# A change to a kernel

A Trainium2 kernel in Tile. Each change is traced through the code before it is run; then its result is given, and at the end why.

## The inputs

From the reference program:

~~~python
D_MODEL = 2048
BATCH = 1
SEQ = 256
DEPTH = 1
MEM_LEN = 256
D_MIX = 2 * D_MODEL
GM_WIDTH = D_MODEL // 2 * 2 // 2 * 2 // 2
GM_WIDTH = D_MIX // 2
GM_GROUPS = 4
GM_CHUNK = 128
SSM_WIDTH = D_MIX - GM_WIDTH
SSM_HEADDIM = 64
SSM_HEADS = SSM_WIDTH // SSM_HEADDIM
SSM_GROUPS = 8
SSM_STATE = 128
SSM_CONV = 4
SSM_CHUNK = 128
SSM_CONV_CH = SSM_WIDTH + 2 * SSM_GROUPS * SSM_STATE
IN_COLS = 2 * GM_WIDTH + SSM_WIDTH + SSM_CONV_CH + SSM_HEADS
XA_HEADS = 4
XA_HEADDIM = D_MODEL // XA_HEADS
D_FF = 5632
EPS = 1e-6
kernel_name = "hybrid_gmlp_ssd_macaron_memxattn"
_drawn_inputs = setup_inputs
def setup_inputs(seed: int = 0) -> dict:
    key = jax.random.key(seed)
    ks = jax.random.split(key, 32)
    f32 = jnp.float32
    def nrm(k, shape, scale):
        return jax.random.normal(k, shape, f32) * scale
    def gain(k, shape):
        return 1.0 + 0.1 * jax.random.normal(k, shape, f32)
    L = DEPTH
    dt0 = jnp.exp(jax.random.uniform(ks[12], (L, SSM_HEADS), f32) * (np.log(0.1) - np.log(0.001)) + np.log(0.001))
    dt_bias = dt0 + jnp.log(-jnp.expm1(-dt0))
    return {
        "x": nrm(ks[0], (BATCH, SEQ, D_MODEL), 1.0),
        "mem": nrm(ks[1], (BATCH, MEM_LEN, D_MODEL), 1.0),
        "ffn1_norm": gain(ks[2], (L, D_MODEL)),
        "ffn1_w_gu": nrm(ks[3], (L, D_MODEL, 2 * D_FF), D_MODEL ** -0.5),
        "ffn1_w_down": nrm(ks[4], (L, D_FF, D_MODEL), D_FF ** -0.5),
        "mix_norm": gain(ks[5], (L, D_MODEL)),
        "w_in": nrm(ks[6], (L, D_MODEL, IN_COLS), D_MODEL ** -0.5),
        "gm_v_norm": gain(ks[7], (L, GM_WIDTH)),
        "gm_w_s": nrm(ks[8], (L, GM_GROUPS, GM_CHUNK, GM_CHUNK), GM_CHUNK ** -0.5),
        "gm_b_s": gain(ks[9], (L, GM_GROUPS, GM_CHUNK)),
        "ssm_conv_w": nrm(ks[10], (L, SSM_CONV, SSM_CONV_CH), SSM_CONV ** -0.5),
        "ssm_conv_b": nrm(ks[11], (L, SSM_CONV_CH), 0.02),
        "ssm_dt_bias": dt_bias,
        "ssm_a_log": jnp.log(jax.random.uniform(ks[13], (L, SSM_HEADS), f32, 1.0, 16.0)),
        "ssm_d": gain(ks[14], (L, SSM_HEADS)),
        "ssm_norm": gain(ks[15], (L, SSM_WIDTH)),
        "w_out": nrm(ks[16], (L, D_MIX, D_MODEL), D_MIX ** -0.5),
        "xa_norm": gain(ks[17], (L, D_MODEL)),
        "mem_norm": gain(ks[18], (L, D_MODEL)),
        "xa_w_q": nrm(ks[19], (L, D_MODEL, D_MODEL), D_MODEL ** -0.5),
        "xa_w_kv": nrm(ks[20], (L, D_MODEL, 2 * D_MODEL), D_MODEL ** -0.5),
        "xa_w_o": nrm(ks[21], (L, D_MODEL, D_MODEL), D_MODEL ** -0.5),
        "ffn2_norm": gain(ks[22], (L, D_MODEL)),
        "ffn2_w_gu": nrm(ks[23], (L, D_MODEL, 2 * D_FF), D_MODEL ** -0.5),
        "ffn2_w_down": nrm(ks[24], (L, D_FF, D_MODEL), D_FF ** -0.5),
        "final_norm": gain(ks[25], (D_MODEL,)),
    }
def setup_inputs(seed=0):
    import zlib
    import numpy as np
    out = dict(_drawn_inputs(seed))
    spreads = {}
    factors = {'ssm_conv_b': 3.972, 'xa_norm': 7.312, 'mem_norm': 5.096, 'ffn2_norm': 6.719}
    for name, (base, spread) in spreads.items():
        noise = np.random.default_rng([zlib.crc32(name.encode()), seed]).standard_normal(out[name].shape)
        drawn = base * np.exp(spread * noise) if base else spread * noise
        out[name] = __import__('jax').numpy.asarray(drawn.astype(out[name].dtype))
    for name, factor in factors.items():
        out[name] = (out[name] * factor).astype(out[name].dtype)
    return out
~~~

## The kernel

This version passes the check below. Parts that the changes do not touch are left out, as marked.

~~~python
from contextlib import ExitStack
import concourse.bass as bass
import concourse.tile as tile
from concourse import mybir
from concourse.masks import make_identity
from concourse._compat import with_exitstack
F32 = mybir.dt.float32
F32R = mybir.dt.float32r
AF = mybir.ActivationFunctionType
ALU = mybir.AluOpType
AX = mybir.AxisListType
PSUM = bass.MemoryType.PSUM
DRAM = bass.MemoryType.DRAM
P = 128
D = 2048
S = 256
NT = S // P
DFF = 5632
GM = 2048
SSM = 2048
# ... lines 21 to 25 left out
XH = 4
XD = D // XH
EPS = 1e-6
BIG = 3.0e38
NC = 512
KG = 4
KP = 2
LOG1P_TERMS = 9
C_FFN1, C_MIX, C_SSM, C_XA, C_MEM, C_FFN2 = (16 * i for i in range(6))
# ... lines 35 to 39 left out
def hybrid_layer(ctx: ExitStack, tc: tile.TileContext, x, mem, w_gu1, w_dn1, w_in, w_s, w_out,
# ... lines 41 to 43 left out
    wraw = ctx.enter_context(tc.tile_pool(name="wraw", bufs=3))
    whigh = ctx.enter_context(tc.tile_pool(name="whigh", bufs=3))
    wlow = ctx.enter_context(tc.tile_pool(name="wlow", bufs=2))
    wsum = ctx.enter_context(tc.tile_pool(name="wsum", bufs=1))
    wshigh = ctx.enter_context(tc.tile_pool(name="wshigh", bufs=1))
    wslow = ctx.enter_context(tc.tile_pool(name="wslow", bufs=1))
    big = ctx.enter_context(tc.tile_pool(name="big", bufs=12))
    tmp = ctx.enter_context(tc.tile_pool(name="tmp", bufs=6))
    small = ctx.enter_context(tc.tile_pool(name="small", bufs=2))
    mm = ctx.enter_context(tc.tile_pool(name="mm", bufs=8, space=PSUM))
    dram = ctx.enter_context(tc.tile_pool(name="dram", bufs=1, space=DRAM))
    steps, put_off = [0], []
    def pe(ins):
        return tc.keep_in_program_order(ins)
    def matmul(out, lhsT, rhs, start=False, stop=False):
        return pe(nc.tensor.matmul(out, lhsT=lhsT, rhs=rhs, start=start, stop=stop))
    def transpose(out, in_, identity):
        return pe(nc.tensor.transpose(out=out, in_=in_, identity=identity))
    def later(fn, by=1):
        put_off.append((steps[0] + by, len(put_off), fn))
# ... lines 64 to 69 left out
    def slot(shape, dtype, name):
        return big.tile(shape, dtype, name=name, tag="slot")
    def half_k(dtype, name):
        return tmp.tile([P, NC], dtype, name=name, tag="t2k")
    def side(name):
# ... lines 75 to 82 stand in the diff
    rowb = const.tile([P, 3, HEADS], F32, name="rowb")
    nc.gpsimd.dma_start(out=rowb, in_=rows.rearrange("(o r) h -> o r h", o=1).broadcast_to([P, 3, HEADS]))
    ident = const.tile([P, P], F32, name="ident")
    make_identity(nc, ident)
    ones = const.tile([P, P], F32, name="ones")
# ... lines 88 to 91 left out
    nc.gpsimd.tensor_tensor(out=pair, in0=ident[:2 * HEADS, :HEADS], in1=ident[:2 * HEADS, HEADS:2 * HEADS], op=ALU.add)
    PLAIN = {(0, 0): 0, (0, 1): 1, (1, 0): 2, (1, 1): 3}
    FOR_SUMS = {(0, 0): 0, (1, 0): 1, (1, 1): 2, (0, 1): 3}
    def load(w, r0, cs, at, fine=False):
        raw = wraw.tile([P, 2 * KP, NC], F32, name="raw")
        rows = w[r0:r0 + KP * P, :]
        if at is PLAIN and cs[1] == cs[0] + NC:
            nc.sync.dma_start(out=raw.rearrange("p (k j) n -> p k j n", j=2), in_=rows[:, cs[0]:cs[0] + 2 * NC].rearrange(
                "(k p) (j n) -> p k j n", p=P, j=2))
            return raw
        if fine:
            for (k, j), b in at.items():
                nc.sync.dma_start(out=raw[:, b, :], in_=rows[k * P:(k + 1) * P, cs[j]:cs[j] + NC])
            return raw
        for j, c in enumerate(cs):
            b, e = at[0, j], at[1, j]
            src = rows[:, c:c + NC]
            if e > b:
                nc.sync.dma_start(out=raw[:, b:e + 1:e - b, :], in_=src.rearrange("(k p) n -> p k n", p=P))
                continue
# ... lines 112 to 117 stand in the diff
        return t
    def low(pool, x, hi, n):
        t = pool.tile([P, 2 * KP, NC], F32R, name="lo")
        nc.vector.tensor_tensor(out=t[:, :n], in0=x[:, :n], in1=hi[:, :n].bitcast(F32), op=ALU.subtract)
        return t
    def split(raw, fine=False):
        if not fine:
            hi = high(whigh, raw, 2 * KP)
            return hi, low(wlow, raw, hi, 2 * KP)
        hi = whigh.tile([P, 2 * KP, NC], F32R, name="hi")
        lo = wlow.tile([P, 2 * KP, NC], F32R, name="lo")
        for b in range(2 * KP):
            nc.scalar.copy(out=hi[:, b], in_=raw[:, b])
            nc.vector.tensor_tensor(out=lo[:, b], in0=raw[:, b], in1=hi[:, b].bitcast(F32), op=ALU.subtract)
        return hi, lo
    def split_sums(raw):
        t = wsum.tile([P, 4, NC], F32, name="sum")
        nc.vector.tensor_tensor(out=t[:, 0:2], in0=raw[:, 0:3:2], in1=raw[:, 3:4].broadcast_to([P, 2, NC]), op=ALU.add)
        nc.vector.tensor_tensor(out=t[:, 2], in0=t[:, 0], in1=raw[:, 2], op=ALU.add)
        nc.vector.tensor_tensor(out=t[:, 3], in0=t[:, 2], in1=raw[:, 1], op=ALU.add)
        hi = high(whigh, raw, 3)
        lo = low(wlow, raw, hi, 3)
# ... lines 140 to 142 left out
    ready = {}
    def proj_tok(w, r0, xts, cs, evac, kts=D // P):
        n = kts // KP
        ps = {}
        for i in range(n):
            hi, lo = split(load(w, r0 + i * KP * P, cs, PLAIN))
            order = [(t, k) for k in range(KP) for t in range(NT)]
            if i in (0, n - 1):
                order.sort()
            for t, k in order:
                if t not in ps:
                    ps[t] = [side("acc") for _ in range(2)]
                kt = i * KP + k
                xt = xts[kt // KG][:, kt % KG, :]
                xh, xl = xt[:, t * P:(t + 1) * P], xt[:, S + t * P:S + (t + 1) * P]
                first, last = kt == 0, kt == n * KP - 1
                for j in range(2):
                    matmul(ps[t][j], xh, hi[:, 2 * k + j], start=first)
                    matmul(ps[t][j], xh, lo[:, 2 * k + j])
                for j in range(2):
                    matmul(ps[t][j], xl, hi[:, 2 * k + j], stop=last)
# ... lines 164 to 173 stand in the diff
        s_at = [m for m, i in enumerate(order) if kinds[i] == "S"]
        c_at = [m for m, i in enumerate(order) if kinds[i] == "C"]
        banks = {}
        def product(name, pairs, stop):
            start = name not in banks
            if start:
                banks[name] = side("acc")
            seq = [x for ah, al, bh, bl in pairs for x in ((ah, bh), (ah, bl), (al, bh))]
            for m, (a, b) in enumerate(seq):
                matmul(banks[name], a, b, start=start and m == 0, stop=stop and m == len(seq) - 1)
        for m, i in enumerate(order):
            end = m == n - 1
            key = (id(w), r0, i, cs)
            sums = kinds[i] == "S"
            raw = ready.pop(key) if key in ready else load(w, r0 + i * KP * P, cs, FOR_SUMS if sums else PLAIN)
            if sums:
                parts = split_sums(raw)
                x = xps[i]
                names = ["m1", "m2", "m3", "m6", "m5", "m7", "m4"]
                if m == s_at[-1]:
                    names = ["m1", "m6", "m5", "m7", "m2", "m3", "m4"]
                for name in names:
                    f, b = {**SOWN, **SHARED}[name]
                    product(name, [(x[:, 0, f], x[:, 1, f], *parts[b])],
                            m == s_at[-1] if name in SHARED else end)
# ... lines 199 to 216 stand in the diff
                    if a == len(turns) // 2 - 1:
                        step(shut=s_at[0] <= m < s_at[-1], of=0.5)
                step(shut=s_at[0] - 1 < m < s_at[-1], of=0.5)
                continue
            step(shut=s_at[0] - 1 < m < s_at[-1])
    def proj_feat(w, xts, n0):
        ps = [side("acc").rearrange("p (c s) -> p c s", c=2) for _ in range(2)]
        for i in range(D // P // (2 * KP)):
            raw = wraw.tile([P, 2 * KP, NC], F32, name="raw")
            nc.sync.dma_start(out=raw, in_=w[2 * i * KP * P:2 * (i + 1) * KP * P, n0:n0 + NC].rearrange(
                "(k p) n -> p k n", p=P))
# ... lines 228 to 241 stand in the diff
        junk = half_k(F32, "junk")
        nc.scalar.activation(junk, src, AF.Square, accum_out=ss)
    def rstd_of(ss, name):
        n = ss.shape[1]
        r = small.tile([P, n], F32, name=f"rstd_{name}", bufs=1)
        ms = small.tile([P, n], F32, name="ms")
        nc.vector.tensor_reduce(out=ms, in_=ss, axis=AX.X, op=ALU.add)
        nc.vector.tensor_scalar(out=ms, in0=ms, scalar1=1.0 / D, scalar2=EPS, op0=ALU.mult, op1=ALU.add)
        nc.gpsimd.tensor_tensor(out=r, in0=ms, in1=neghalf[:, :n], op=ALU.pow)
        return r
    def to_operand(srcs, dst, q, c0=None, of=None):
        of = q if of is None else of
        ps = side("tpose").rearrange("p (k s) -> p k s", k=2)
        for k in range(2):
            for t in range(NT):
                transpose(out=ps[:, k, t * P:(t + 1) * P],
                          in_=srcs[t][:, (of + k) * P:(of + k + 1) * P], identity=ident)
        if c0 is None:
            hi = nc.scalar.copy(out=dst[:, q:q + 2, :S], in_=ps)
            lo = nc.vector.tensor_tensor(out=dst[:, q:q + 2, S:], in0=ps,
                                         in1=dst[:, q:q + 2, :S].bitcast(F32), op=ALU.subtract)
        else:
            for k in range(2):
                sc = col[:, c0 + of + k:c0 + of + k + 1]
                hi = nc.scalar.activation(dst[:, q + k, :S], ps[:, k, :], AF.Copy, scale=sc)
                lo = nc.vector.scalar_tensor_tensor(out=dst[:, q + k, S:], in0=ps[:, k, :], scalar=sc,
                                                    in1=dst[:, q + k, :S].bitcast(F32),
                                                    op0=ALU.mult, op1=ALU.subtract)
        return hi.ins, lo.ins
    def operand_later(srcs, to, name, c0=None, by=1):
        def half(q):
            if q == 0:
                to.append(slot([P, KG, 2 * S], F32R, name))
            return to_operand(srcs, to[at], q, c0)
        at = len(to) + sum(1 for o in owed if o is to)
        owed.append(to)
        def first():
            owed.remove(to)
            assert len(to) == at
            half(0)
            later(lambda: half(2), by=0)
# ... lines 283 to 318 stand in the diff
                                             op=ALU.subtract)
            return hi.ins, lo.ins
        def later(self, srcs, c0=None, by=1):
            for q in (0, 2):
                later(lambda q=q: self.add(srcs, q, c0), by)
    class Normed:
        def __init__(self, name, c0, kinds=None):
            self.name, self.c0 = name, c0
            self.xts = [] if kinds is None else Pieces(kinds, f"xp_{name}")
            self.ss = small.tile([P, NT, 4], F32, name=f"ss_{name}", bufs=1)
        def chunk(self, n, by=1):
            srcs = [h[n][:, t, :] for t in range(NT)]
            if isinstance(self.xts, Pieces):
                for i in (2 * n, 2 * n + 1):
                    later(lambda i=i: self.xts.put(i, srcs, i % 2 * KP, self.c0 + n * KG),
                          {4: 1, 6: 1.5, 5: 2.5, 7: 3}.get(i, by))
                later(lambda: self.stats(n), 3)
            else:
                operand_later(srcs, self.xts, f"xt_{self.name}{n}", self.c0 + n * KG, by)
                self.stats(n)
        def stats(self, n):
            for t in range(NT):
# ... lines 341 to 379 stand in the diff
                        total(g, ps, g, ALU.subtract if t else ALU.add)
                        nc.scalar.activation(g, g, AF.Silu, scale=nrm.rstd[:, t:t + 1])
                        return
                    total(u, ps, u)
                    nc.vector.scalar_tensor_tensor(out=g, in0=u, scalar=nrm.rstd[:, t:t + 1], in1=g,
                                                   op0=ALU.mult, op1=ALU.mult)
                    gs.append(g)
                if c == 0:
                    proj_sum(w_gu, 0, nrm.xts, FIRST_KINDS, (c * NC, DFF + c * NC), mid, evac, FIRST, fine)
# ... lines 389 to 429 stand in the diff
        n1.xts.put(i, [h[n][:, t, :] for t in range(NT)], q, n1.c0 + n * KG)
    idle = const.tile([P, S], F32, name="idle")
    nc.vector.memset(idle, 0.0)
    def keep_busy(n):
# ... lines 434 to 448 stand in the diff
    rstd_b, upper, lim = misc[:, 1536:1792], misc[:, 1792:1920], misc[:, 1920:2048]
    misc2 = wshigh.tile([P, 4, NC], F32, name="hi").rearrange("p a n -> p (a n)")
    nc.gpsimd.memset(upper, 1.0)
    nc.gpsimd.affine_select(out=upper, in_=upper, pattern=[[1, P]], compare_op=ALU.is_ge, fill=0.0,
                            base=0, channel_multiplier=-1)
# ... lines 454 to 456 left out
    U0, V0, Z0, X0, B0, DT0 = 0, GM, 2 * GM, 2 * GM + SSM, 2 * GM + 2 * SSM, 2 * GM + 2 * SSM + 2048
    rstd = nx.rstd
    def spread_rstd():
        rb_ps = side("rb")
        for t in range(NT):
            diag = half_k(F32, "diag")
            nc.vector.tensor_scalar(out=diag[:, :P], in0=ident, scalar1=rstd[:, t:t + 1], scalar2=None, op0=ALU.mult)
            matmul(rb_ps[:, t * P:(t + 1) * P], ones, diag[:, :P], start=True, stop=True)
        nc.scalar.copy(out=rstd_b, in_=rb_ps[:, :S])
    later(spread_rstd, by=3)
# ... lines 467 to 470 left out
    turn = [0]
# ... lines 472 to 484 left out
    raw_dt = wraw.tile([P, KG, NC], F32, name="raw")
# ... lines 486 to 488 left out
        wd = whigh.tile([P, 2 * KP, NC], F32R, name="hi").rearrange("p a n -> p (a n)")[:, :2 * NC]
        wd = wd.rearrange("p (k h) -> p k h", h=2 * HEADS)
        nc.scalar.copy(out=wd[:, :, :HEADS], in_=raw_dt)
# ... lines 492 to 497 left out
        nc.scalar.copy(out=dtf[:2 * HEADS, :], in_=pdt[:2 * HEADS, :])
# ... lines 499 to 512 left out
        nc.scalar.activation(ex, ex, AF.Exp, scale=-1.0)
# ... lines 514 to 553 left out
        ps = side("tpose")
# ... lines 555 to 557 left out
    for c in range(4):
        ps = proj_feat(w_in, nx.xts, B0 + c * NC)
        if c == 0:
            later(raw_dts)
        dst = bt if c < 2 else ctr
# ... lines 563 to 577 left out
        ps = proj_feat(w_in, nx.xts, X0 + c * NC)
# ... lines 579 to 610 left out
    def scan_apply(t, j):
        dec, xdt = scan["dec"], scan["xdt"]
        for q in range(2):
            yp = side("yp").rearrange("p (h d) -> p h d", d=HD)
            for i in range(8):
                hh = q * 8 + i
# ... lines 617 to 648 left out
        ps = side("tpose")
        for g in range(4):
            transpose(out=ps[:, g * P:(g + 1) * P], in_=wsr[:, g, :], identity=ident)
        nc.scalar.copy(out=wst, in_=ps.rearrange("p (g t) -> p g t", g=4))
        nc.gpsimd.affine_select(out=wst, in_=wst, pattern=[[0, 4], [1, P]], compare_op=ALU.is_ge, fill=0.0,
                                base=0, channel_multiplier=-1)
    later(gate_weights, by=2)
    v = [slot([P, 4, NC], F32, f"v{t}") for t in range(NT)]
    ss_v = small.tile([P, NT, 4], F32, name="ss_v", bufs=1)
    for i, (by, to) in enumerate(((3, 7), (7, 10), (13, 17), (17, 21))):
        later(lambda i=i: scan_start(i // 2, i % 2), by=by)
        later(lambda i=i: scan_apply(i // 2, i % 2), by=to)
    for c in (0, 2):
        def evac(t, ps):
            for j in range(2):
                nc.scalar.activation(v[t][:, c + j, :], ps[j], AF.Gelu_apprx_tanh, scale=rstd[:, t:t + 1])
                sum_sq(ss_v[:, t, c + j:c + j + 1], v[t][:, c + j, :])
        proj_tok(w_in, 0, nx.xts, (V0 + c * NC, V0 + (c + 1) * NC), evac)
    wss = []
    def mixed_weights():
        rstd_v = rstd_of(ss_v, "v")
        for t in range(NT):
            w1 = half_k(F32, "wss").rearrange("p (g t) -> p g t", g=4)
            nc.vector.tensor_scalar(out=w1, in0=wst, scalar1=rstd_v[:, t:t + 1], scalar2=None, op0=ALU.mult)
            wss.append(w1)
    def make_mixed(g):
        wn = half_k(F32, "wn")
        nc.gpsimd.dma_start(out=wn, in_=gm_vn[:, g * NC:(g + 1) * NC].broadcast_to([P, NC]))
        for t in range(NT):
            mx = side("mixed")
            matmul(mx, wss[t][:, g, :], v[t][:, g, :], start=True, stop=True)
            nc.vector.tensor_tensor(out=v[t][:, g, :], in0=mx, in1=wn, op=ALU.mult)
# ... lines 681 to 687 stand in the diff
            for j in range(2):
                g = half_k(F32, "gate")
                nc.scalar.activation(g, ps[j], AF.Gelu_apprx_tanh, scale=rstd[:, t:t + 1])
                nc.vector.scalar_tensor_tensor(out=g, in0=v[t][:, c + j, :],
                                               scalar=col[:, C_GB + c + j:C_GB + c + j + 1],
                                               in1=g, op0=ALU.add, op1=ALU.mult)
# ... lines 694 to 700 stand in the diff
            for j in range(2):
                g = half_k(F32, "gate")
                nc.scalar.activation(g, ps[j], AF.Silu, scale=rstd[:, t:t + 1])
                ys = y[t][:, (c + j) * 8:(c + j + 1) * 8, :].rearrange("p h d -> p (h d)")
                nc.vector.tensor_tensor(out=ys, in0=ys, in1=g, op=ALU.mult)
# ... lines 706 to 724 stand in the diff
    def prep_mem():
        ms = [slot([P, 4, NC], F32, f"mem{t}") for t in range(NT)]
        ss_mem = small.tile([P, NT, 4], F32, name="ss_mem", bufs=1)
        for t in range(NT):
            nc.gpsimd.dma_start(out=ms[t].rearrange("p c n -> p (c n)"), in_=mem[t * P:(t + 1) * P, :])
            for c in range(4):
                sum_sq(ss_mem[:, t, c:c + 1], ms[t][:, c, :])
        rstd_mem = rstd_of(ss_mem, "mem")
        for t in range(NT):
            nc.vector.tensor_scalar(out=ms[t], in0=ms[t], scalar1=rstd_mem[:, t:t + 1], scalar2=None, op0=ALU.mult)
        return ms
    def head_feat(w, xts, hd, name):
        dst = slot([P, KG, 2 * S], F32R, name)
        ps = proj_feat(w, xts, hd * XD)
# ... lines 739 to 751 stand in the diff
    def attend(hd, kt):
        lg = side("logits").rearrange("p (t m) -> p t m", t=NT)
        for t in range(NT):
            for i in range(4):
                qh, ql = qts[hd][:, i, t * P:(t + 1) * P], qts[hd][:, i, S + t * P:S + (t + 1) * P]
                matmul(lg[:, t, :], qh, kt[:, i, :S], start=(i == 0), stop=False)
                matmul(lg[:, t, :], qh, kt[:, i, S:])
                matmul(lg[:, t, :], ql, kt[:, i, :S], start=False, stop=(i == 3))
        mx = small.tile([P, NT], F32, name="mx")
        nc.vector.tensor_reduce(out=mx, in_=lg, axis=AX.X, op=ALU.max)
        nc.vector.scalar_tensor_tensor(out=mx, in0=mx, scalar=-1.0, in1=lscale, op0=ALU.mult, op1=ALU.mult)
        pr = half_k(F32, "probs").rearrange("p (t m) -> p t m", t=NT)
        sm = small.tile([P, NT], F32, name="sm")
        for t in range(NT):
            nc.scalar.activation(pr[:, t, :], lg[:, t, :], AF.Exp, bias=mx[:, t:t + 1], scale=lscale[:, t:t + 1],
                                 accum_out=sm[:, t:t + 1])
        nc.vector.reciprocal(out=sm, in_=sm)
        for t in range(NT):
            nc.vector.tensor_scalar(out=pr[:, t, :], in0=pr[:, t, :], scalar1=sm[:, t:t + 1], scalar2=None, op0=ALU.mult)
        later(lambda: turn_probs(hd, pr), by=2)
    def turn_probs(hd, pr):
        tps = side("tpose").rearrange("p (m s) -> p m s", m=2)
        for m in range(2):
            for t in range(NT):
                transpose(out=tps[:, m, t * P:(t + 1) * P], in_=pr[:, t, m * P:(m + 1) * P], identity=ident)
        split_to(pts[hd // 2][:, hd % 2], tps)
# ... lines 778 to 787 stand in the diff
            for m in range(NT):
                pt = pts[hd // 2][:, hd % 2, m, :]
# ... lines 790 to 809 stand in the diff
    def finish(n, t):
        if n not in fws:
# ... lines 812 to 830 stand in the diff
    import numpy as np
    import concourse.bacc as bacc
    from concourse.bass_utils import run_bass_kernel_spmd
    a = {k: np.asarray(v) for k, v in inputs.items()}
# ... lines 835 to 840 left out
    arrays = {
        "x": a["x"][0], "mem": a["mem"][0], "w_gu1": a["ffn1_w_gu"][0], "w_dn1": a["ffn1_w_down"][0],
        "w_in": a["w_in"][0], "w_s": a["gm_w_s"][0], "w_out": a["w_out"][0], "w_q": a["xa_w_q"][0],
        "w_kv": a["xa_w_kv"][0], "w_o": a["xa_w_o"][0], "w_gu2": a["ffn2_w_gu"][0], "w_dn2": a["ffn2_w_down"][0],
        "cols": cols, "rows": rows, "gm_vn": a["gm_v_norm"], "fin": a["final_norm"].reshape(1, D),
# ... lines 846 to 848 left out
    args = {k: nc.dram_tensor(f"in_{k}", v.shape, mybir.dt.from_np(v.dtype), kind="ExternalInput").ap()
            for k, v in arrays.items()}
    out = nc.dram_tensor("out_0", (S, D), F32, kind="ExternalOutput").ap()
# ... lines 852 to 855 left out
~~~

## The check

Each version is built for the chip and then run in the instruction-level simulator with its race detector on. The run must end, and the outputs must be finite and agree with the reference within bounds. A version can fail by a data race, a semaphore race, a deadlock, NaN or inf, wrong values, a read of memory that it has not written, or a refusal by the build. The simulator fills memory that was never written with NaN and refuses most reads of bytes that still belong to an earlier tile. Tile gives a tile its slot at its first write; tiles of one tag take their slots in the order in which the code first writes them, while other ready work may be reordered; a deadlock over slots is found when the kernel is built.

## Change 1, to the kernel above

~~~diff
--- before.py
+++ after.py
@@ -75,8 +75,13 @@
         return mm.tile([P, NC], F32, name=name, tag="bank")
     h = [const.tile([P, NT, NC], F32, name=f"h{n}") for n in range(4)]
     x_v = x.rearrange("(t p) d -> p t d", p=P)
+    def x_load(i, queue=nc.sync):
+        c = i * KP * P
+        queue.dma_start(out=h[c // NC][:, :, c % NC:c % NC + KP * P], in_=x_v[:, :, c:c + KP * P])
+    x_load(0, nc.scalar)
     col = const.tile([P, N_COLS], F32, name="col")
     nc.scalar.dma_start(out=col, in_=cols)
+    x_load(2, nc.scalar)
     warm = const.tile([P, 1], F32, name="warm")
     nc.vector.memset(warm, 0.0)
     nc.scalar.activation(warm, warm, AF.Silu)
@@ -112,6 +117,11 @@
             for k, x in enumerate((b, e)):
                 nc.sync.dma_start(out=raw[:, x, :], in_=src[k * P:(k + 1) * P, :])
         return raw
+    def behind(instructions):
+        order = ExitStack()
+        for ins in instructions:
+            order.enter_context(tc.issue_after(ins))
+        return order
     def high(pool, x, n):
         t = pool.tile([P, 2 * KP, NC], F32R, name="hi")
         nc.scalar.copy(out=t[:, :n], in_=x[:, :n])
@@ -164,10 +174,14 @@
                 if last:
                     evac(t, ps[t])
             step()
-    SOWN = {"m2": (3, 1), "m3": (7, 2), "m4": (2, 6)}
-    SHARED = {"m1": (1, 0), "m6": (6, 5), "m5": (5, 3), "m7": (4, 4)}
-    FORM = {(1, 0): 0, (0, 0): 1, (1, 1): 2, (0, 1): 3}
+    SOWN = {"m2": (2, 1), "m3": (7, 2), "m4": (3, 6)}
+    SHARED = {"m1": (0, 0), "m6": (6, 5), "m5": (5, 3), "m7": (4, 4)}
     HOME = {(0, 0): "m2", (0, 1): "m3", (1, 0): "m4", (1, 1): "c11"}
+    def tokens(x, k, t=None):
+        f, n = (0, NT) if t is None else (t, 1)
+        if len(x.shape) == 4:
+            return tuple(x[:, i, 2 * k + f:2 * k + f + n].rearrange("p f s -> p (f s)") for i in range(2))
+        return tuple(x[:, k, i * S + f * P:i * S + (f + n) * P] for i in range(2))
     def proj_sum(w, r0, xps, kinds, cs, mid, evac, order=None, fine=0):
         n = len(kinds)
         order = list(range(n)) if order is None else order
@@ -199,18 +213,15 @@
                     if m == s_at[-1] and name == "m7":
                         mid([banks[k] for k in ("m1", "m6", "m5", "m7")])
             else:
-                hi, lo = split(raw, m < fine)
                 x = xps[i]
-                def tok(t, k):
-                    if len(x.shape) == 4:
-                        return x[:, 0, FORM[t, k]], x[:, 1, FORM[t, k]]
-                    return x[:, k, t * P:(t + 1) * P], x[:, k, S + t * P:S + (t + 1) * P]
+                with behind(xps.made[i] if m < fine else ()):
+                    hi, lo = split(raw, m < fine)
                 turns = [((t, j), range(KP)) for t, j in HOME]
                 if m < fine:
                     turns = [((t, j), (k,)) for k in range(KP) for j in range(2) for t in range(NT)]
                 for a, ((t, j), ks) in enumerate(turns):
                     name = HOME[t, j]
-                    product(name, [(*tok(t, k), hi[:, 2 * k + j], lo[:, 2 * k + j]) for k in ks],
+                    product(name, [(*tokens(x, k, t), hi[:, 2 * k + j], lo[:, 2 * k + j]) for k in ks],
                             m == (c_at[-1] if name == "c11" else n - 1))
                     if end and ks[-1] == KP - 1:
                         evac(t, j, banks[name])
@@ -228,14 +239,18 @@
             hi, lo = split(raw)
             for k in range(2 * KP):
                 kt = 2 * i * KP + k
-                xt = xts[kt // KG][:, kt % KG, :]
+                if isinstance(xts, Pieces):
+                    xh, xl = tokens(xts[kt // KP], kt % KP)
+                else:
+                    xt = xts[kt // KG][:, kt % KG, :]
+                    xh, xl = xt[:, :S], xt[:, S:]
                 first, last = kt == 0, kt == D // P - 1
                 for c in range(4):
                     cs = slice(c * P, (c + 1) * P)
                     o = ps[c // 2][:, c % 2, :]
-                    matmul(o, hi[:, k, cs], xt[:, :S], start=first and c % 2 == 0)
-                    matmul(o, hi[:, k, cs], xt[:, S:])
-                    matmul(o, lo[:, k, cs], xt[:, :S], stop=last and c % 2 == 1)
+                    matmul(o, hi[:, k, cs], xh, start=first and c % 2 == 0)
+                    matmul(o, hi[:, k, cs], xl)
+                    matmul(o, lo[:, k, cs], xh, stop=last and c % 2 == 1)
             step()
         return ps
     def sum_sq(ss, src):
@@ -283,36 +298,43 @@
         later(first, by)
     owed = []
     class Pieces(dict):
-        def __init__(self, kinds, name):
-            self.kinds, self.name, self.half = kinds, name, None
+        def __init__(self, kinds, name, half=None):
+            self.kinds, self.name, self.half, self.made = kinds, name, half, {}
         def add(self, srcs, q, c0):
             return self.put(len(self), srcs, q, c0)
+        def home(self, at):
+            kind = self.kinds[at]
+            if kind == "S":
+                dst = slot([P, 2, 8, P], F32R, self.name + "s")
+            elif self.half is None:
+                two = slot([P, 2, KP, 2 * S], F32R, self.name)
+                dst, self.half = two[:, 0], two[:, 1]
+            else:
+                dst, self.half = self.half, None
+            self[at] = dst
+            return dst
         def put(self, at, srcs, q, c0):
-            kind = self.kinds[at]
-            if kind == "C":
-                if self.half is None:
-                    two = slot([P, 2, KP, 2 * S], F32R, self.name)
-                    dst, self.half = two[:, 0], two[:, 1]
-                else:
-                    dst, self.half = self.half, None
-                self[at] = dst
-                return to_operand(srcs, dst, 0, c0, q)
-            dst = slot([P, 2, 8, P], F32R, self.name + "s")
-            self[at] = dst
+            dst = self.home(at)
+            if self.kinds[at] == "C":
+                self.made[at] = to_operand(srcs, dst, 0, c0, q)
+                return
             ps = side("tpose").rearrange("p (f s) -> p f s", f=4)
-            for f, (t, k) in enumerate(((1, 0), (0, 0), (1, 1), (0, 1))):
+            for f in range(4):
+                k, t = divmod(f, 2)
                 transpose(out=ps[:, f], in_=srcs[t][:, (q + k) * P:(q + k + 1) * P], identity=ident)
+            self.made[at] = self.sums(dst, ps, None if c0 is None else c0 + q)
+        def sums(self, dst, ps, c0=None):
             a = half_k(F32, "forms").rearrange("p (f s) -> p f s", f=4)
             if c0 is None:
                 nc.scalar.copy(out=a, in_=ps)
             else:
                 for k in range(2):
                     nc.scalar.activation(a[:, 2 * k:2 * k + 2], ps[:, 2 * k:2 * k + 2], AF.Copy,
-                                         scale=col[:, c0 + q + k:c0 + q + k + 1])
+                                         scale=col[:, c0 + k:c0 + k + 1])
             b = half_k(F32, "forms").rearrange("p (f s) -> p f s", f=4)
-            nc.vector.tensor_tensor(out=b[:, 0:2], in0=a[:, 0:1].broadcast_to([P, 2, P]), in1=a[:, 1:3], op=ALU.subtract)
-            nc.vector.tensor_tensor(out=b[:, 2], in0=a[:, 1], in1=b[:, 1], op=ALU.subtract)
-            nc.vector.tensor_tensor(out=b[:, 3], in0=a[:, 3], in1=b[:, 2], op=ALU.subtract)
+            nc.vector.tensor_tensor(out=b[:, 0:2], in0=a[:, 1:2].broadcast_to([P, 2, P]), in1=a[:, 0:4:3], op=ALU.subtract)
+            nc.vector.tensor_tensor(out=b[:, 2], in0=a[:, 0], in1=b[:, 1], op=ALU.subtract)
+            nc.vector.tensor_tensor(out=b[:, 3], in0=a[:, 2], in1=b[:, 2], op=ALU.subtract)
             for x, f0, f1 in ((a, 0, 4), (b, 4, 8)):
                 hi = nc.scalar.copy(out=dst[:, 0, f0:f1], in_=x)
                 lo = nc.vector.tensor_tensor(out=dst[:, 1, f0:f1], in0=x, in1=dst[:, 0, f0:f1].bitcast(F32),
@@ -341,39 +363,54 @@
                 sum_sq(self.ss[:, t, n:n + 1], h[n][:, t, :])
             if n == 3:
                 self.rstd = rstd_of(self.ss, self.name)
-    def add_proj(w, r0, xts, scale, done=None, **kw):
-        for n in range(0, 4, 2):
-            def evac(t, ps):
-                for j in range(2):
-                    hh = h[n + j][:, t, :]
-                    nc.vector.scalar_tensor_tensor(out=hh, in0=ps[j], scalar=scale, in1=hh, op0=ALU.mult, op1=ALU.add)
-            proj_tok(w, r0, xts, (n * NC, (n + 1) * NC), evac, **kw)
+    def axpy(y, a, x):
+        nc.vector.scalar_tensor_tensor(out=y, in0=x, scalar=a, in1=y, op0=ALU.mult, op1=ALU.add)
+    def parts_of(banks):
+        m1, m6, m5, m7 = banks
+        a, z, y, y2 = (half_k(F32, "part") for _ in range(4))
+        nc.scalar.copy(out=a, in_=m1)
+        total(z, m6, a, ALU.subtract)
+        total(y, m5, z)
+        total(z, m7, z)
+        total(y2, m7, y)
+        return a, y, z, y2
+    def add_sum(w, r0, xps, kinds, order, scale, done=None, each=None):
+        for n in (0, 2):
+            def mid(banks):
+                m1, m6, m5, m7 = banks
+                a, v, y = (half_k(F32, "part") for _ in range(3))
+                nc.scalar.copy(out=a, in_=m1)
+                total(v, m6, a, ALU.subtract)
+                axpy(h[n][:, 0, :], scale, a)
+                total(y, m5, v)
+                total(v, m7, v)
+                axpy(h[n + 1][:, 0, :], scale, y)
+                total(y, m7, y)
+                axpy(h[n][:, 1, :], -scale, v)
+                axpy(h[n + 1][:, 1, :], scale, y)
+            def evac(t, j, ps):
+                axpy(h[n + j][:, t, :], scale, ps)
+                if each is not None:
+                    each(n + j, t)
+            proj_sum(w, r0, xps, kinds[n // 2], (n * NC, (n + 1) * NC), mid, evac, order)
             if done is not None:
                 done(n)
                 done(n + 1)
-    def axpy(y, a, x):
-        nc.vector.scalar_tensor_tensor(out=y, in0=x, scalar=a, in1=y, op0=ALU.mult, op1=ALU.add)
     def total(out, a, b, op=ALU.add):
         nc.vector.tensor_tensor(out=out, in0=a, in1=b, op=op)
     GU_KINDS = "CSCSCSCC"
     FIRST_KINDS, FIRST = "CCCCCSCC", [0, 2, 4, 6, 1, 3, 5, 7]
-    DN_KINDS = {5: ("CCSCCSCCCC", None), 6: ("CCCCSCCSCCSC", [0, 1, 2, 3, 4, 5, 6, 7, 8, 10, 9, 11])}
+    DN_KINDS = {5: ("CCSCSCSCCC", None), 6: ("CCCCSCCSCCSS", [0, 1, 4, 2, 10, 3, 7, 5, 11, 6, 8, 9])}
     def ffn(nrm, w_gu, w_dn, done=None, each=None, fine=0):
         for c_from, c_to in ((0, 5), (5, 11)):
             kinds, turn = DN_KINDS[c_to - c_from]
-            hts = Pieces(kinds, "hid")
+            hts = Pieces(kinds, "hid", nrm.xts.half)
+            nrm.xts.half = None
             for c in range(c_from, c_to):
                 m = {}
                 gs = []
                 def mid(banks):
-                    m1, m6, m5, m7 = banks
-                    for name in ("m1", "z", "y", "y2"):
-                        m[name] = half_k(F32, "part")
-                    nc.scalar.copy(out=m["m1"], in_=m1)
-                    total(m["z"], m6, m["m1"], ALU.subtract)
-                    total(m["y"], m5, m["z"])
-                    total(m["z"], m7, m["z"])
-                    total(m["y2"], m7, m["y"])
+                    m["m1"], m["y"], m["z"], m["y2"] = parts_of(banks)
                 def evac(t, j, ps):
                     g, u = (m["z"], m["y2"]) if t else (m["m1"], m["y"])
                     if j == 0:
@@ -389,41 +426,17 @@
                 else:
                     proj_sum(w_gu, 0, nrm.xts, GU_KINDS, (c * NC, DFF + c * NC), mid, evac)
                 hts.later(gs)
-            for n in (0, 2):
-                def mid(banks):
-                    m1, m6, m5, m7 = banks
-                    a, v, y = (half_k(F32, "part") for _ in range(3))
-                    nc.scalar.copy(out=a, in_=m1)
-                    total(v, m6, a, ALU.subtract)
-                    axpy(h[n][:, 0, :], 0.5, a)
-                    total(y, m5, v)
-                    total(v, m7, v)
-                    axpy(h[n + 1][:, 0, :], 0.5, y)
-                    total(y, m7, y)
-                    axpy(h[n][:, 1, :], -0.5, v)
-                    axpy(h[n + 1][:, 1, :], 0.5, y)
-                def evac(t, j, ps):
-                    axpy(h[n + j][:, t, :], 0.5, ps)
-                    if each is not None and c_to == 11:
-                        each(n + j, t)
-                proj_sum(w_dn, c_from * NC, hts, kinds, (n * NC, (n + 1) * NC), mid, evac, turn)
-                if done is not None and c_to == 11:
-                    done(n)
-                    done(n + 1)
+            last = c_to == 11
+            add_sum(w_dn, c_from * NC, hts, (kinds, kinds), turn, 0.5, done if last else None, each if last else None)
     n1 = Normed("ffn1", C_FFN1, GU_KINDS)
-    nc.sync.dma_start(out=h[0][:, :, :KP * P], in_=x_v[:, :, :KP * P])
-    def first_load(i):
-        ready[id(w_gu1), 0, i, (0, DFF)] = load(w_gu1, i * KP * P, (0, DFF), PLAIN, fine=i == 0)
-    def x_load(i):
-        c = i * KP * P
-        nc.sync.dma_start(out=h[c // NC][:, :, c % NC:c % NC + KP * P], in_=x_v[:, :, c:c + KP * P])
-    first_load(0)
-    x_load(2)
-    first_load(2)
-    for i in (1, 4):
-        x_load(i)
+    def first_load(i, fine=False):
+        ready[id(w_gu1), 0, i, (0, DFF)] = load(w_gu1, i * KP * P, (0, DFF), PLAIN, fine)
+    first_load(0, True)
+    first_load(2, True)
+    x_load(4)
+    x_load(6)
     first_load(4)
-    for i in (3, 6, 5, 7):
+    for i in (1, 3, 5, 7):
         x_load(i)
     def x_operand(i):
         n, q = i // 2, i % 2 * KP
@@ -434,15 +447,15 @@
         ps = side("idle")
         for i in range(n):
             matmul(ps[:, :S], idle[:, :P], idle, start=True, stop=True)
-    keep_busy(6)
+    keep_busy(3)
     x_operand(0)
-    keep_busy(4)
-    for i, by in ((2, 0.5), (1, 1.5), (4, 1.5), (6, 2), (3, 2.5), (5, 3), (7, 3.5)):
+    keep_busy(2)
+    for i, by in ((2, 0.5), (4, 1), (6, 1.5), (1, 2), (3, 2.5), (5, 3), (7, 3.5)):
         later(lambda i=i: x_operand(i), by=by)
     for n in range(4):
         later(lambda n=n: n1.stats(n), by=4 + n / 2)
     nx = Normed("mix", C_MIX)
-    ffn(n1, w_gu1, w_dn1, nx.chunk, fine=1)
+    ffn(n1, w_gu1, w_dn1, nx.chunk, fine=2)
     misc = wsum.tile([P, 4, NC], F32, name="sum").rearrange("p a n -> p (a n)")
     btok = misc[:, :1024].rearrange("p (g n) -> p g n", g=GROUPS)
     wst = misc[:, 1024:1536].rearrange("p (g t) -> p g t", g=4)
@@ -681,7 +694,8 @@
     mixed_weights()
     for g in range(4):
         later(lambda g=g: make_mixed(g), by=2 + g)
-    ats = []
+    OUT_KINDS = "CCCCSCSC", "SCSCSCSC"
+    ats = Pieces(OUT_KINDS[0], "at")
     for c in (0, 2):
         gss = [[], []]
         def evac(t, ps):
@@ -694,7 +708,7 @@
                 gss[j].append(g)
         proj_tok(w_in, 0, nx.xts, (U0 + c * NC, U0 + (c + 1) * NC), evac)
         for j in range(2):
-            operand_later(gss[j], ats, "at", by=1 + j)
+            ats.later(gss[j], by=1 + j)
     ss_m = small.tile([P, NT, 4], F32, name="ss_m", bufs=1)
     for c in (0, 2):
         def evac(t, ps):
@@ -706,19 +720,22 @@
                 sum_sq(ss_m[:, t, c + j:c + j + 1], ys)
         proj_tok(w_in, 0, nx.xts, (Z0 + c * NC, Z0 + (c + 1) * NC), evac)
     rstd_m = rstd_of(ss_m, "m")
-    mts = []
+    mts = Pieces(OUT_KINDS[1], "mt")
     def m_operand(c):
         gs = []
         for t in range(NT):
             ys = y[t][:, c * 8:c * 8 + 8, :].rearrange("p h d -> p (h d)")
             nc.vector.tensor_scalar(out=ys, in0=ys, scalar1=rstd_m[:, t:t + 1], scalar2=None, op0=ALU.mult)
             gs.append(ys)
-        operand_later(gs, mts, "mt", C_SSM + c * KG)
+        mts.later(gs, C_SSM + c * KG)
     for c in range(4):
-        later(lambda c=c: m_operand(c), by=2 + c)
-    add_proj(w_out, 0, ats, 1.0, kts=GM // P)
+        later(lambda c=c: m_operand(c), by=1 + c)
     na = Normed("xa", C_XA)
-    add_proj(w_out, GM, mts, 1.0, na.chunk, kts=SSM // P)
+    class Both:
+        made = {}
+        def __getitem__(self, i):
+            return ats[i] if i < 8 else mts[i - 8]
+    add_sum(w_out, 0, Both(), ("CCCCCCSC" + OUT_KINDS[1], OUT_KINDS[0] + OUT_KINDS[1]), None, 1.0, na.chunk)
     def split_to(dst, src):
         nc.scalar.copy(out=dst[:, :, :S], in_=src)
         nc.vector.tensor_tensor(out=dst[:, :, S:], in0=src, in1=dst[:, :, :S].bitcast(F32), op=ALU.subtract)
@@ -739,13 +756,14 @@
         for i in range(2):
             split_to(dst[:, 2 * i:2 * i + 2, :], ps[i])
         return dst
-    qts, mem_ts = [], []
+    MEM_KINDS = "CCCCCCSS"
+    qts, mem_ts = [], Pieces(MEM_KINDS, "memt")
     for hd in range(XH):
         qts.append(head_feat(w_q, na.xts, hd, "qt"))
         if hd == 0:
             ms = prep_mem()
         for c in ((), (0,), (1, 2), (3,))[hd]:
-            operand_later([ms[t][:, c, :] for t in range(NT)], mem_ts, "memt", C_MEM + c * KG)
+            mem_ts.later([ms[t][:, c, :] for t in range(NT)], C_MEM + c * KG)
     lscale = small.tile([P, NT], F32, name="lscale", bufs=1)
     nc.vector.tensor_scalar(out=lscale, in0=na.rstd, scalar1=float(XD) ** -0.5, scalar2=None, op0=ALU.mult)
     pts = [slot([P, 2, 2, 2 * S], F32R, f"pts{i}") for i in range(2)]
@@ -778,10 +796,9 @@
     for hd in range(XH):
         kt = head_feat(w_kv, mem_ts, hd, "kt")
         later(lambda hd=hd, kt=kt: attend(hd, kt))
-    ots = []
+    O_KINDS = "CCCSCSCC"
+    ots = Pieces(O_KINDS, "ot")
     def weigh(hd, vv, q):
-        if q == 0:
-            ots.append(slot([P, KG, 2 * S], F32R, "ot"))
         op = side("o").rearrange("p (k s) -> p k s", k=2)
         for k in range(2):
             fs = slice((q * 2 + k) * P, (q * 2 + k + 1) * P)
@@ -790,20 +807,29 @@
                 matmul(op[:, k, :], vv[:, m, 0, fs], pt[:, :S], start=(m == 0), stop=False)
                 matmul(op[:, k, :], vv[:, m, 0, fs], pt[:, S:])
                 matmul(op[:, k, :], vv[:, m, 1, fs], pt[:, :S], start=False, stop=(m == NT - 1))
-        split_to(ots[hd][:, q * 2:q * 2 + 2, :], op)
+        at = len(ots)
+        dst = ots.home(at)
+        if O_KINDS[at] == "C":
+            split_to(dst, op)
+        else:
+            ots.sums(dst, op.rearrange("p k (t s) -> p (k t) s", t=NT))
     for hd in (0, 2):
         vvs = [slot([P, 2, 2, XD], F32R, "vv") for _ in range(2)]
-        def evac(m, ps):
-            for j in range(2):
-                nc.scalar.copy(out=vvs[j][:, m, 0, :], in_=ps[j])
-                nc.vector.tensor_tensor(out=vvs[j][:, m, 1, :], in0=ps[j], in1=vvs[j][:, m, 0, :].bitcast(F32),
-                                        op=ALU.subtract)
-        proj_tok(w_kv, 0, mem_ts, (D + hd * XD, D + (hd + 1) * XD), evac)
+        parts = {}
+        def mid(banks):
+            parts.update(enumerate(parts_of(banks)))
+        def evac(m, j, ps):
+            x = parts[2 * m + j]
+            total(x, ps, x, ALU.subtract if (m, j) == (1, 0) else ALU.add)
+            nc.scalar.copy(out=vvs[j][:, m, 0, :], in_=x)
+            nc.vector.tensor_tensor(out=vvs[j][:, m, 1, :], in0=x, in1=vvs[j][:, m, 0, :].bitcast(F32),
+                                    op=ALU.subtract)
+        proj_sum(w_kv, 0, mem_ts, MEM_KINDS, (D + hd * XD, D + (hd + 1) * XD), mid, evac, [0, 1, 2, 6, 3, 7, 4, 5])
         for j in range(2):
             for q in range(2):
                 later(lambda hd=hd, j=j, q=q, vv=vvs[j]: weigh(hd + j, vv, q), by=1 + j)
     n2 = Normed("ffn2", C_FFN2, GU_KINDS)
-    add_proj(w_o, 0, ots, 1.0, n2.chunk, kts=D // P)
+    add_sum(w_o, 0, ots, (O_KINDS, O_KINDS), None, 1.0, n2.chunk)
     ss_f = small.tile([P, NT, 4], F32, name="ss_f", bufs=1)
     o_v = out.rearrange("(t p) d -> p t d", p=P)
     fws = {}
@@ -812,19 +838,19 @@
             fws[n] = half_k(F32, "fw")
             nc.gpsimd.dma_start(out=fws[n], in_=fin[:, n * NC:(n + 1) * NC].broadcast_to([P, NC]))
         sum_sq(ss_f[:, t, n:n + 1], h[n][:, t, :])
+        if n < 2:
+            nc.vector.tensor_tensor(out=h[n][:, t, :], in0=h[n][:, t, :], in1=fws[n], op=ALU.mult)
         if n < 3:
-            nc.vector.tensor_tensor(out=h[n][:, t, :], in0=h[n][:, t, :], in1=fws[n], op=ALU.mult)
             return
         r = rstd_of(ss_f[:, t:t + 1, :], f"f{t}")
         for m in (3, 0, 2, 1):
             o = h[m][:, t, :]
-            if m == 3:
-                nc.vector.scalar_tensor_tensor(out=o, in0=o, scalar=r, in1=fws[n], op0=ALU.mult, op1=ALU.mult)
-            elif m == 2:
-                nc.vector.tensor_scalar(out=o, in0=o, scalar1=r, scalar2=None, op0=ALU.mult)
+            if m > 1:
+                nc.vector.scalar_tensor_tensor(out=o, in0=o, scalar=r, in1=fws[m], op0=ALU.mult, op1=ALU.mult)
             else:
                 nc.scalar.mul(o, o, r)
-            (nc.scalar if t and m < 2 else nc.sync).dma_start(out=o_v[:, t, m * NC:(m + 1) * NC], in_=o)
+            queue = nc.sync if m > 1 else nc.scalar if t else nc.gpsimd
+            queue.dma_start(out=o_v[:, t, m * NC:(m + 1) * NC], in_=o)
     ffn(n2, w_gu2, w_dn2, each=finish)
     assert not put_off
 def kernel(**inputs):
~~~

### Trace

1. The hunks, in order:
 - `x_load` moves up; pieces 0 and 2 of x go on the ScalarE queue into `h[0]` and `h[1]`.
 - `behind` wraps `tc.issue_after` over `made` instructions.
 - `SOWN`, `SHARED` and `tokens` renumber the forms of an "S" operand `[P,2,8,P]`.
 - `proj_sum` uses `tokens` and orders fine splits; `proj_feat` accepts `Pieces`.
 - `Pieces` gains `half`, `made`, `home` and `sums`; all its operands take tag "slot" of pool `big`, `bufs=12`.
 - `add_proj` becomes `add_sum`; `parts_of` is factored out (tag "t2k", six slots).
 - `DN_KINDS` changes; `hts` receives `nrm.xts.half`.
 - The start-up loads and their order change.
 - `ats`, `mts`, `mem_ts` and `ots` become `Pieces`; `Both` joins the first two.
 - The vv evacuation goes through `proj_sum`; `finish` moves its gain multiply and its DMA queues.

2. Form numbering. The old order was f = (t1,k0),(t0,k0),(t1,k1),(t0,k1). Now `k, t = divmod(f, 2)` gives a0=A00, a1=A10, a2=A01, a3=A11, written A[t,k]. `b[:, 0:2]` = a1 − a[0:4:3] = A10−A00, A10−A11. b2 = a0−b1 = A00−A10+A11, and b3 = a2−b2. The old lines give the same four values. m2 took A01 at old index 3, now 2; m4 took A11 at old 2, now 3; m1 took A00 at old 1, now 0. Scaling uses `a[:, 2*k:2*k+2]` with `col[:, c0+k]`, and the caller passes `c0 + q`. Each pair still has one k. The algebra is unchanged.

3. `tokens`. For a 4-D operand with t=1, k=1 it reads form 3, which is A11. With t=None it reads forms 2k and 2k+1, 256 contiguous columns with token tile 0 first. For a 3-D operand it reads `x[:, k, i*S+f*P : ...]`, as the old lines did. `proj_feat` therefore gets xh and xl of 256 columns each, closed by `n` being `NT`.

4. `sums` from `weigh`. `op` is `[P,2,256]`; `p k (t s) -> p (k t) s` puts form 2k+t in place, which matches step 2. ScalarE reads PSUM and writes SBUF, which is legal. The "C" branch writes `dst` `[P,2,512]` through `split_to`, also matching.

5. Start-up. Are pieces 0 and 2 made before `xps.made[i]` is read? `FIRST` begins 0, 2. `x_operand(0)` runs before `ffn`, and piece 2 is queued at by=0.5 while `step(..., of=0.5)` runs halfway through m=0. Both entries of `made` exist, since `put` stores the pair for each kind. `first_load` stores keys for i=0, 2, 4, the first three taken. x pieces 4, 6, 1, 3, 5, 7 are each still loaded once. This closes.

6. Slots of `big` in the first FFN. `n1.xts` has kinds "CSCSCSCC": five C and three S. At `hts = Pieces(kinds, "hid", nrm.xts.half)` only piece 0 has been put, so `half` is the second half of its tile A. `hts` takes that half and `nrm.xts.half = None` follows. Pieces 2 and 4 then share B, and 6 and 7 share C. That is A, B, C plus three S tiles: 6 slots.
 The first `hts` has "CCSCSCSCCC", counted: C at 0,1,3,5,7,8,9 (seven), S at 2,4,6 (three). The first C goes in A's half, six more fill three tiles, plus three S: 6 new slots. The total is 12 of 12.
 In the second range, "CCCCSCCSCC" covers c=5 to 9: four C tiles and two S, 6 more, again 12. The last "SS" come from c=10, after the gate product that ends the reads of `n1.xts`. That fits.

7. The same count for the second FFN. What is `n2.xts.half` when `ffn(n2, ...)` begins? `add_sum` calls `done(0)` and `done(1)` after its first column pass. Pieces 0 to 3 are queued at by=1 and run during the second pass of eight operands. The body of `step` is left out, but the printed delays put them well inside that pass. Kinds are C, S, C, S: piece 0 opens a tile and piece 2 takes its half, so `half` is None.
 `done(2)` and `done(3)` run after the last product of that pass. Pieces 4, 6, 5, 7 wait for by=1, 1.5, 2.5 and 3 and are put inside `ffn`, after `hts` was built. So `hts.half` starts as None.

8. Consequence for slots. In `n2.xts`, piece 4 opens a tile, 6 takes its half, and 7 opens another whose second half goes into `n2.xts.half`, which the first `hts` no longer looks at. `n2.xts` holds three C tiles and three S tiles: 6.
 The first `hts` opens C tiles at pieces 0 (shared with 1), 3 (with 5), 7 (with 8) and 9: four. S tiles at 2, 4, 6: three. That is 7, and 6 + 7 = 13 tiles against `bufs=12`. The old "CCSCCSCCCC" had eight C in four tiles and two S: 6, so 12.

9. Can any of the twelve be released before piece 9 is written? The six tiles of `n2.xts` are read again by the gate and up products of c=5 to 10, which come after the whole `add_sum` of c_from=0. The matmuls go through `keep_in_program_order`, so those reads cannot move ahead. The hid tiles are read in the pass n=0 and again in n=2; every piece is still owed a read in n=2. Piece 9 is the last operand of pass n=0 (order None gives 0 to 9), so n=2 cannot start before it. The first write of piece 9 waits for a slot, each slot waits for a matmul behind the one that reads piece 9, and that matmul waits for piece 9. The cycle is closed, and no engine timing changes it.

10. Could an earlier phase fail first? For `w_out`: `ats` has six C (three tiles) plus two S, 5; `mts` has four S plus two C tiles, 6; total 11. During pass n=2, `na.chunk` wants two more tiles, 13 in all. There pieces 0 and 1 of `ats` are finished at m=1, and their tile frees while the PE proceeds, so the wait ends. The homes of `y` are left out, so its overlap with `mts` cannot be totalled.

11. Remaining places. In the vv evacuation `parts` is refilled by `mid` before `evac`: m=0 uses a, y; m=1 uses z, y2; only (1,0) subtracts, as `ffn` does for its g. In `finish`, n<2 is pre-multiplied and m>1 uses `fws[m]`; n=2 was loaded at `fws[n]` earlier. Each output chunk is stored once. No fault is seen there.

12. Weighing. Values and operand rules hold wherever printed. The firm finding is steps 7 to 9: the leftover half is handed over when `hts` is built, which works for `n1` but yields None for `n2`, so thirteen live tiles need twelve slots. The remaining doubt is the unseen `step`, which would have to leave an odd number of C pieces put at entry. The forecast is a slot deadlock found at build.

Verdict before the run: it deadlocks (chance of passing: 10 in 100).

### Result

The version deadlocked.

~~~text
DeadlockException: Deadlock detected!
Tile hid_15630 (needed by I-15636, InstTensorCopy from kernel.py::275) is waiting for a slot of tag 'slot' of pool 'big' (bufs=12); all of that tag's slots are held by hid_14374, hid_14696, hid_15325, hids_14680, hids_14995, hids_15309, xp_ffn2_13695, xp_ffn2_14036, xp_ffn2_14138, xp_ffn2s_13705, xp_ffn2s_13731, xp_ffn2s_14105.
Tile acc_15702 (needed by I-15703, InstMatmult from kernel.py::59) is waiting for a slot of tag 'bank' of pool 'mm' (bufs=8); all of that tag's slots are held by acc_15595, acc_15602, acc_15609, acc_15616, acc_15684, acc_15694, acc_15698, tpose_15631.
Tile hi_15751 (needed by I-15752, InstTensorCopy from kernel.py::127) is waiting for a slot of tag 'hi' (without tag= or offset=, a tile's tag is its name) of pool 'wshigh' (bufs=1); all of that tag's slots are held by hi_15680.
Tile lo_15780 (needed by I-15781, InstTensorTensor from kernel.py::131) is waiting for a slot of tag 'lo' (without tag= or offset=, a tile's tag is its name) of pool 'wlow' (bufs=2); all of that tag's slots are held by lo_15713, lo_15749.
Tile hi_15814 (needed by I-15815, InstTensorCopy from kernel.py::127) is waiting for a slot of tag 'hi' (without tag= or offset=, a tile's tag is its name) of pool 'whigh' (bufs=3); all of that tag's slots are held by hi_15711, hi_15747, hi_15778.
Tile sum_15810 (needed by I-15811, InstTensorTensor from kernel.py::145) is waiting for a slot of tag 'sum' (without tag= or offset=, a tile's tag is its name) of pool 'wsum' (bufs=1); all of that tag's slots are held by sum_15743.
Tile raw_15885 (needed by I-15886, InstDMACopy from kernel.py::104) is waiting for a slot of tag 'raw' (without tag= or offset=, a tile's tag is its name) of pool 'wraw' (bufs=3); all of that tag's slots are held by raw_15776, raw_15806, raw_15855.
If the tiles on a line above must be live at the same time, raise bufs= for their tag or give some of them another tag.
  line 878, in kernel: with tile.TileContext(nc) as tc:
~~~

## Trying a fix

Steps 7 to 9 found this: the six `xp_ffn2` tiles and six hid tiles are the twelve holders, and hid_15630 is the thirteenth. The repair hands the spare half over after the products of c=0, when piece 7 has opened it and no hid piece has been put.

~~~diff
--- before.py
+++ after.py
@@ -405,6 +405,5 @@
         for c_from, c_to in ((0, 5), (5, 11)):
             kinds, turn = DN_KINDS[c_to - c_from]
-            hts = Pieces(kinds, "hid", nrm.xts.half)
-            nrm.xts.half = None
+            hts = Pieces(kinds, "hid")
             for c in range(c_from, c_to):
                 m = {}
@@ -426,4 +425,6 @@
                 else:
                     proj_sum(w_gu, 0, nrm.xts, GU_KINDS, (c * NC, DFF + c * NC), mid, evac)
+                if c == 0:
+                    hts.half, nrm.xts.half = nrm.xts.half, None
                 hts.later(gs)
             last = c_to == 11
~~~

The products of c=0 read all eight `xts` pieces before hid piece 0 is queued, so piece 7's spare half exists. Seven "C" pieces then need three new tiles, plus three "S" tiles: 6 + 6 = 12 in both FFNs. The second range gets no half and keeps its six. The first FFN now shares piece 7's tile instead of piece 0's. The main risk is a hidden fault in the final range, `finish`, or the numerical bounds. Chance of passing: 84 in 100.

The patched version passed the check.

The run confirms that the build now orders every write and that the outputs stay within bounds; the patched version was not run on a chip. The patch cures the fault: each `hts` of the c=0 range inherits a half that exists. It adds no explicit ordering edge and gives up no part of the change. In the first FFN only the pairing of pieces within tiles differs, and the c=0 range of the second FFN now shares a tile too. No other printed place hands over a half.

## Why change 1 failed

The rule comes from the code and the message: the build deadlocks when more tiles of a tag must be live than `bufs` allows and each slot is released only behind the write that waits for one. A half tile saves a slot only if it is read after the deferred write that opens its tile. Before the change no half had to be inherited, because the even number of C pieces in "CCSCCSCCCC" filled whole tiles.

On a chip. The build stops while the instructions are being ordered, so no program exists and nothing reaches a chip.

The trace in hindsight. The forecast was right, and steps 7 to 9 decided it; they hold. Steps 5 and 7 leaned on the left-out body of `step`. The message settles the doubt in step 12, since no half was inherited. Step 10 left the overlap with `y` open; the deadlock named is the later one, and the patched version, which leaves that phase alone, passed.

To carry over. When leftover half-tiles are handed from one tile set to another, check at what point the half is read against when the deferred writes that create it run, for every caller, and recount live tiles against `bufs` with and without the half.
